# A change to a kernel

A Trainium2 kernel in Tile. Each change is traced through the code before it is run; then its result is given, and at the end why.

## The inputs

From the reference program:

~~~python
D_MODEL = 1024
BATCH = 1
SEQ = 512
DEPTH = 1
DEC_BATCH = 8
DEC_SEQ = 1
PAST_LEN = 2048
PAGE_SIZE = 128
HEAD_DIM = 64
NSA_WIDTH = D_MODEL // 2
NSA_HEADS = NSA_WIDTH // HEAD_DIM
NSA_GROUPS = 2
NSA_REP = NSA_HEADS // NSA_GROUPS
CMP_BLOCK = 32
CMP_STRIDE = 16
CMP_HIDDEN = 128
SEL_BLOCK = 64
SEL_TOPN = 16
WINDOW = 512
FORCE_BONUS = 1.0e4
DIFF_WIDTH = D_MODEL - NSA_WIDTH
DIFF_VDIM = 2 * HEAD_DIM
DIFF_HEADS = DIFF_WIDTH // DIFF_VDIM
MIX_WIDTH = NSA_WIDTH + DIFF_WIDTH
D_FF = ((8 * D_MODEL // 3 + 255) // 256) * 256
CONV_W = 3
ROPE_THETA = 10000.0
Q_BLOCK = 128
RMS_EPS = 1e-6
ATTN_SCALE = 1.0 / math.sqrt(HEAD_DIM)
KV_W = NSA_GROUPS * HEAD_DIM
SPLITS = (NSA_WIDTH, KV_W, KV_W, KV_W, KV_W, KV_W, KV_W, NSA_HEADS * 3,
          DIFF_HEADS * 2 * HEAD_DIM, DIFF_HEADS * 2 * HEAD_DIM, DIFF_WIDTH)
IN_WIDTH = NSA_WIDTH + 6 * KV_W + NSA_HEADS * 3 + 2 * DIFF_HEADS * 2 * HEAD_DIM + DIFF_WIDTH
kernel_name = "nsa_diffattn_parallel_convffn_step"
~~~

The reference program's inputs, by name, type and shape:

~~~text
x_prompt: float32 [1, 512, 1024]
x_sample: float32 [8, 1, 1024]
cache_cmp_k: float32 [1, 160, 128, 2, 64]
cache_cmp_v: float32 [1, 160, 128, 2, 64]
cache_sel_k: float32 [1, 160, 128, 2, 64]
cache_sel_v: float32 [1, 160, 128, 2, 64]
cache_diff_k: float32 [1, 160, 128, 4, 2, 64]
cache_diff_v: float32 [1, 160, 128, 4, 128]
cache_win_k: float32 [1, 8, 512, 2, 64]
cache_win_v: float32 [1, 8, 512, 2, 64]
state_ffn_conv: float32 [1, 8, 2, 5632]
page_table: int32 [8, 16]
attn_norm: float32 [1, 1024]
w_in: float32 [1, 1024, 2840]
cmp_pos_k: float32 [1, 32, 64]
cmp_w1_k: float32 [1, 2048, 128]
cmp_w2_k: float32 [1, 128, 64]
cmp_pos_v: float32 [1, 32, 64]
cmp_w1_v: float32 [1, 2048, 128]
cmp_w2_v: float32 [1, 128, 64]
lambda_q1: float32 [1, 64]
lambda_k1: float32 [1, 64]
lambda_q2: float32 [1, 64]
lambda_k2: float32 [1, 64]
subln_g: float32 [1, 128]
w_out: float32 [1, 1024, 1024]
ffn_norm: float32 [1, 1024]
w_up: float32 [1, 1024, 5632]
conv_w: float32 [1, 3, 5632]
conv_b: float32 [1, 5632]
w_down: float32 [1, 2816, 1024]
final_norm: float32 [1024]
~~~

## The kernel

This version passes the check below. Parts that the changes do not touch are left out, as marked.

~~~python
import numpy as np
import concourse.bacc as bacc
import concourse.bass as bass
import concourse.tile as tile
from concourse import mybir
from concourse.bass_utils import run_bass_kernel_spmd
F32 = mybir.dt.float32
F32R = mybir.dt.float32r
BF16 = mybir.dt.bfloat16
I32 = mybir.dt.int32
AF = mybir.ActivationFunctionType
OP = mybir.AluOpType
# ... lines 13 to 189 left out
        self.t, self.eng, self.of = None, None, None
# ... lines 191 to 206 left out
class Issue:
# ... lines 208 to 234 left out
    def step(self, p):
        up, self.cur = self.cur, p
        try:
            while True:
# ... lines 239 to 246 left out
                elif isinstance(r, float):
# ... lines 248 to 337 left out
def _build(tc, T, plan, last):
    nc = tc.nc
    te, ve, se, ge, sy = nc.tensor, nc.vector, nc.scalar, nc.gpsimd, nc.sync
# ... lines 341 to 348 left out
    def stt(out, a, s, b, o0, o1, **kw):
        ve.scalar_tensor_tensor(out=out, in0=a, scalar=s, in1=b, op0=o0, op1=o1, **kw)
    def tt(eng, out, a, b, op):
        eng.tensor_tensor(out=out, in0=a, in1=b, op=op)
    def ts(eng, out, a, s, op=OP.mult):
        eng.tensor_scalar(out=out, in0=a, scalar1=s, scalar2=None, op0=op)
    def split(hi, lo, src, eng=None):
        act(hi, src)
        sub(eng or ve, lo, src, f32(hi))
    def flat(ap):
        return ap.rearrange("p a b -> p (a b)")
    pend = []
    def tick():
        for g in list(pend):
            try:
                next(g)
            except StopIteration:
                pend.remove(g)
    def chain(gs):
        for g in gs:
            yield from g
    def drain_pend():
        while pend:
            tick()
    def drive(main, side=None, rate=0.0):
        acc = 0.0
        for _ in main:
            tick()
            acc += rate
            while side is not None and acc >= 1.0:
                acc -= 1.0
                if next(side, None) is None:
                    side = None
    PSP = Pool(tc, "PS", space=PSUM)
    ROLE = {"acc": (0, 1, 2, 3), "m": (4, 5), "k": (6, 7), "s": (0, 1, 7, 2), "o": (3,), "v": (6,)}
    turn = dict.fromkeys(ROLE, 0)
    def ps(role):
        b = ROLE[role][turn[role] % len(ROLE[role])]
        turn[role] += 1
        return PSP(f"bank{b}", [128, 512])
    G = Pool(tc, "G")
    cst = G("cst", [128, _CST.shape[1]])
    C = {k: cst[:, o:o + n] for k, (o, n) in _OFF.items()}
    ident = C["ident"]
    nrm = G("nrm", [128, 25])
    ptt = G("ptt", [1, 2 * B * NPAGE], I32)
    lam = G("lam", [128, 8])
    ones = G("ones", [128, 8])
    cm = G("cm", [128, S])
    def whl(n=1028):
        return G("wh", [128, 1028], F32R, 2)[:, :n], G("wl", [128, 1028], F32R, 2)[:, :n]
    raw, prep = {}, {}
    def load_w(pool, key, src, n=1024):
        raw[key] = pool("wr", [128, 1024], F32, 3)
        sy.dma_start(out=raw[key][:, :n], in_=src)
    def prep_w(key, eng=None, n=1024):
        prep[key] = whl(n)
        split(*prep[key], raw[key][:, :n], eng)
    numbers = {}
    def page(dst, src, i):
        k = i - i % 16
        if k not in numbers:
            numbers.clear()
            numbers[k] = nc.values_load_multi_w_load_instructions(
                ptt[0:1, k:k + 16], engines=[mybir.EngineType.SP], min_val=0, max_val=NPOOL - 1,
                skip_runtime_bounds_check_because="entries of the page table")[1]
        sy.dma_start(out=dst, in_=src[bass.ds(numbers[k][i - k], 1)].rearrange("o p f -> (o p) f"))
    def rms(pool, ssq, n, nt=NT):
        ssq = ssq if isinstance(ssq, list) else [ssq]
        p = ps("m")
        blk = [(c, min(128, nt - c)) for c in range(0, nt, 128)]
        nb = len(blk)
        sm = pool("rsm", [128, 4, 5], F32, 2)
        if nt % 128:
            ve.memset(sm, 1.0)
        for j, (c, w) in enumerate(blk):
            for i, s in enumerate(ssq):
                mm(p[:w, j:j + 1], s[:, c:c + w], ones[:, 0:1], i == 0, i == len(ssq) - 1)
        full = sum(w == 128 for _, w in blk)
        for lo, hi, w in ((0, full, 128), (full, nb, blk[-1][1])):
# ... lines 429 to 441 stand in the diff
            q = ps("m")
            for j in range(j0, min(j0 + 4, nb)):
                w = blk[j][1]
                te.transpose(q[:, (j - j0) * 128:(j - j0) * 128 + w],
                             sm[:w, 3, j:j + 1].to_broadcast([w, 128]), ident[:w, :w])
            out.append(q)
        yield out
    A = Pool(tc, "A", side="right")
    qr = [A(f"q{r}", [128, NT]) for r in range(4)]
    dqr = [A(f"dq{r}", [128, NT]) for r in range(4)]
    Qzc = A("Qzc", [128, 2, 4, 32])
    Qzs = A("Qzs", [128, 2, 4, 32])
    Qcn = A("Qcn", [128, 64])
    Qcd = A("Qcd", [128, 4, 32])
    gN = A("gN", [128, 4, 24])
    gB = A("gB", [128, 2, 3])
    gC = A("gC", [64, 3])
    P = Pool(tc, "P", side="right")
    zst = {t: P(f"z{t}", [128, NT]) for t in (T_SK, T_SV, T_WK, T_WV) + T_DK + T_DV}
    Sd = P("Sd", [128, NB + 8])
    Sn = P("Sn", [128, 2])
    fac = P("fac", [128, 16])
    qu = [P(f"qu{r}", [128, NT]) for r in range(4)]
    pch = {kv: P("ph" + kv, [128, 8, 2, 68], F32R) for kv in "kv"}
    Q0 = Pool(tc, "Q0", side="right")
    w1 = {("k", i): (Q0(f"w1h{i}", [128, 8, 128], F32R), Q0(f"w1l{i}", [128, 8, 128], F32R)) for i in range(2)}
    KR = Pool(tc, "KR", side="right")
    NK = 7
    X = Pool(tc, "X")
    xh = X("xh", [128, KT, NT], F32R)
    xl = X("xl", [128, KT, NT], F32R)
    rstd = X("rstd", [128, NT])
    cosT = X("cos", [128, NT])
    sinT = X("sin", [128, NT])
    cst1 = X("cst1", [128, 448])
    lamt = X("lamt", [128, 256])
    pos = X("pos", [128, 2, 8, 2])
    Qzd = X("Qzd", [128, 4, 256])
    Qcu = X("Qcu", [128, 64])
    ORDER = list(T_DQ) + list(T_Q) + [T_G, T_CK, T_CV, T_SK, T_WK] + list(T_DK) + [T_SV, T_WV] + list(T_DV)
    def wsrc(t):
        return T["w_in"][t].rearrange("p k m -> p (k m)")
    ve.memset(ones, 1.0)
    ge.memset(Qzd, 0.0)
    ge.memset(Qcd, 0.0)
    act(lam[:, 0:1], ones[:, 0:1], AF.Exp)
    warm = ps("k")
    for _ in range(5):
        mm(warm[0:32, :], Qzd[:, 0, 0:32], flat(Qzd)[:, 0:512], True, True)
    sy.dma_start(out=nrm, in_=T["norms"])
    xr = {}
    def load_x(k):
        if k % 2 == 0:
            xr[k] = KR("kp", [128, 1040], F32, NK)
            xr[k + 1] = xr[k]
        sy.dma_start(out=xr[k][:, NT * (k % 2):NT * (k % 2) + NT], in_=T["xT"][k])
    t0, t1, t2 = ORDER[:3]
    for t in (t0, t1):
        raw[t] = X("wr", [128, 1024], F32, 3)
        prep[t] = whl(1024)
    halves = [slice(0, 512), slice(512, 1024)]
    load_x(0)
    sy.dma_start(out=raw[t0][:, halves[0]], in_=wsrc(t0)[:, halves[0]])
    load_x(1)
    sy.dma_start(out=raw[t0][:, halves[1]], in_=wsrc(t0)[:, halves[1]])
    for k in range(2, KT):
        load_x(k)
    sy.dma_start(out=raw[t1], in_=wsrc(t1))
    load_w(X, t2, wsrc(t2))
    sy.dma_start(out=ptt, in_=T["pt"])
    sy.dma_start(out=cst, in_=T["cst"])
    sy.dma_start(out=cosT, in_=T["cos"])
    sy.dma_start(out=sinT, in_=T["sin"])
    sy.dma_start(out=cst1, in_=T["cst1"])
    sy.dma_start(out=lamt, in_=T["lam"].to_broadcast([128, 256]))
    sy.dma_start(out=pos.rearrange("p a b c -> p (a b c)"), in_=T["pos"])
    def x_at(k):
        return xr[k][:, NT * (k % 2):NT * (k % 2) + NT]
    def x_parts(k):
        act(xh[:, k], x_at(k), scale=nrm[:, k:k + 1])
        stt(xl[:, k], x_at(k), nrm[:, k:k + 1], f32(xh[:, k]), OP.mult, OP.subtract)
# ... lines 523 to 525 left out
    tt(ge, rstd, x_at(0), x_at(0), OP.mult)
    for k in range(1, 4):
        sq = X("tmp", [128, NT], F32, 2)
        tt(ge, sq, x_at(k), x_at(k), OP.mult)
        tt(ge, rstd, rstd, sq, OP.add)
# ... lines 531 to 539 left out
    for k in range(5, KT):
        sq = X("z", [128, NT], F32, 3)
        act(sq, x_at(k), AF.Square)
        tt(ve, ss2, ss2, sq, OP.add)
    tt(ve, rstd, rstd, ss2, OP.add)
# ... lines 545 to 565 left out
    def f_sub(out, a, b, n):
        return [("dve", tdve(n), lambda: sub(ve, out, a, b)), ("pool", tpool2(n), lambda: sub(ge, out, a, b))]
    def f_copy3(out, in_, n):
        return f_copy(out, in_, n) + [("pool", tcopy(n), lambda: ge.tensor_copy(out=out, in_=in_))]
    def f_copy(out, in_, n):
        return [("act", tact(n), lambda: act(out, in_)), ("dve", tdve2(n), lambda: ve.tensor_copy(out=out, in_=in_))]
    def p_setup():
        def f():
            ve.memset(cm[:, 0:S - 128], 0.0)
            ve.tensor_copy(out=cm[:, S - 128:], in_=cst1[:, 320:448])
            for t in (Qzs, Qzc, Qcn, Qcu):
                ge.memset(t, 0.0)
        yield ("dve", 0.45, f), E("memset")
        def f():
            for j in range(2):
                s = X("lamp", [128, 64])
                stt(s, lamt[:, 128 * j:128 * j + 64], 1.0, lamt[:, 128 * j + 64:128 * j + 128],
# ... lines 583 to 585 left out
        def f():
            tt(ve, lam[:, 4:5], lam[:, 2:3], lam[:, 3:4], OP.subtract)
            ve.tensor_scalar(out=lam[:, 5:6], in0=lam[:, 4:5], scalar1=float(0.8 - 0.6), scalar2=-1.0,
                             op0=OP.add, op1=OP.mult)
            stt(lam[:, 6:7], C["dm"][:, 1:2], lam[:, 5:6], C["dm"][:, 0:1], OP.mult, OP.add)
            ts(ve, lam[:, 7:8], nrm[:, 24:25], float(1.0 - (0.8 - 0.6)))
        yield ("dve", 0.7, f), E("lam")
    def p_cos(z, t, e):
        yield ("pool", tpool2(NT), lambda: tt(ge, t, z, cosT, OP.mult)), e
    def p_rope(z, dst, *sets):
# ... lines 596 to 605 left out
        yield (("dve", tdve(NT), lambda: tt(ve, dst, dst, t, OP.add)), sl.done) + sets
    def p_sample_q(h, z):
# ... lines 608 to 619 left out
        yield ("dve", 0.2, lambda: tt(ve, q[:, 0], q[:, 0], q[:, 1], OP.add)),
# ... lines 621 to 668 left out
    def p_gate(z, done):
        g9 = X("g9", [24, NT])
        yield f_copy(g9, z[32:56], NT),
        yield ("dve", tdve(NT), lambda: tt(ve, z[0:24], z[0:24], g9, OP.add)),
        yield ("act", tact(NT), lambda: act(z[0:24], z[0:24], AF.Tanh, scale=0.5)),
        yield ("dve", tdve2(NT), lambda: ve.tensor_scalar(out=z[0:24], in0=z[0:24], scalar1=0.5, scalar2=0.5,
                                                          op0=OP.mult, op1=OP.add)),
# ... lines 676 to 707 left out
        def f():
            ve.tensor_reduce(out=gB, in_=gt[:, 0:2].rearrange("p a (b c) -> p a c b", c=3), axis=AX.X, op=OP.add)
            ve.tensor_reduce(out=gC, in_=gt[0:64, 2].rearrange("p (b c) -> p c b", c=3), axis=AX.X, op=OP.add)
        yield ("dve", 0.4, f, PS), E("after", T_G)
    def p_chunks(kv, z):
# ... lines 713 to 723 left out
        def f():
            split(h[:, :, 64:66], l[:, :, 64:66], pos[:, "kv".index(kv)])
            ge.memset(f32(pch[kv][:, :, :, 66:68]), 0.0)
# ... lines 727 to 854 left out
    def p_new_scores():
# ... lines 856 to 868 left out
        def f():
            p = box["p"]
            j = X("nj", [128, 8])
            stt(j, p[:, 0:8], 1.0, C["db"], OP.mult, OP.mult, accum_out=Sd[:, NB:NB + 1])
            ve.memset(Sn, NEG)
            for b2 in range(2):
                j = X("nj", [128, 8])
                stt(j[0:32], p[0:32, 8 + 8 * b2:16 + 8 * b2], 1.0, C["nj"][0:32, 8 * b2:8 * b2 + 8], OP.mult, OP.mult,
# ... lines 877 to 879 left out
    def p_diff_softmax():
# ... lines 881 to 888 left out
        def f():
            ve.tensor_reduce(out=fac[:, 11:12], in_=fac[:, 6:11], axis=AX.X, op=OP.add)
# ... lines 891 to 896 left out
    def f_scale(x, s, n):
        return [("dve", tdve2(n), lambda: ts(ve, x, x, s)), ("pool", tpool(n), lambda: ts(ge, x, x, s)),
# ... lines 899 to 970 left out
    def p_stage2():
# ... lines 972 to 980 left out
        def f():
            ge.memset(w2p, 0.0)
            ge.memset(vcp, 0.0)
        yield ("pool", 0.6, f),
        def f():
# ... lines 986 to 988 left out
            ve.tensor_scalar(out=flat(madd), in0=C["mcmp"], scalar1=-NEG, scalar2=NEG, op0=OP.mult, op1=OP.add)
# ... lines 990 to 1012 left out
    def p_split():
        yield E("w", NIN - 1)
        yield E("pg", 0, 0)
        for n, (b, kv, sh) in enumerate(cunits):
            sl = WH.slot()
            yield sl
            def f():
                chl[n] = whl() + (sl,)
                for a in chl[n][:2]:
                    ge.memset(f32(a[:, 1024:1028]), 0.0)
# ... lines 1023 to 1090 left out
    def p_gelu(kv, acc, n, asl, box):
# ... lines 1092 to 1103 left out
        yield ("dve", tdve2(n), lambda: ve.tensor_scalar(out=hy, in0=hy, scalar1=CB, scalar2=CA,
                                                         op0=OP.mult, op1=OP.add)),
        yield ("dve", tdve(n), lambda: tt(ve, hy, hy, hx, OP.mult)),
        yield ("act", tact(n), lambda: act(hy, hy, AF.Tanh)),
        yield ("dve", tdve(n), lambda: stt(hy, hy, 1.0, hx, OP.add, OP.mult)),
# ... lines 1109 to 1146 left out
    def p_group_post(kv, acc, asl):
# ... lines 1148 to 1151 left out
        yield ("dve", 0.22, lambda: tt(ve, gs[:, 1], gs[:, 0], acc[:, 66:132], OP.add), PS), asl.done
# ... lines 1153 to 1177 left out
    def p_cmp(r):
# ... lines 1179 to 1187 left out
        def f():
            s1 = box["s"] = C1("s1", [128, 4, 2, 32], F32, 1)
            tt(ve, s1, box["p"][:, 0:256].rearrange("p (a b c) -> p a b c", b=2, c=32),
               madd[:, :, None, :].to_broadcast([128, 4, 2, 32]), OP.add)
        yield ("dve", tdve(256), f, PS), sl.done
        s1 = box["s"]
        sm = C1("sm", [128, 3, 8], F32, 1)
        yield ("dve", tdve(256), lambda: ve.tensor_reduce(
            out=sm[:, 0], in_=s1.rearrange("p a b c -> p (a b) c"), axis=AX.X, op=OP.max), PS),
        yield ("dve", tdve(256), lambda: tt(ve, s1, s1, bc(sm[:, 0]), OP.subtract)),
        yield ("act", tact(256), lambda: act(s1, s1, AF.Exp, scale=SC)),
        m01 = C["mcmp"].rearrange("p (a b) -> p a b", b=32)[:, :, None, :].to_broadcast([128, 4, 2, 32])
        yield ("pool", tpool2(256), lambda: tt(ge, s1, s1, m01, OP.mult)),
        def f():
            ve.tensor_reduce(out=sm[:, 1], in_=s1.rearrange("p a b c -> p (a b) c"), axis=AX.X, op=OP.add)
            ve.tensor_scalar(out=sm[:, 1], in0=sm[:, 1], scalar1=1e-30, scalar2=None, op0=OP.max)
            ve.reciprocal(out=sm[:, 2], in_=sm[:, 1])
            s2 = sm[:, 2].rearrange("p (a b) -> p a b", b=2)
            tt(ve, s2, s2, gN[:, :, 3 * r:24:12], OP.mult)
        yield ("dve", 1.0, f),
        yield ("pool", tpool2(256), lambda: tt(ge, Pc[:, :, r], s1, bc(sm[:, 2]), OP.mult)), E("Pc", r)
    def p_cmp_sample(b2):
# ... lines 1210 to 1246 left out
        def g():
            ve.memset(sc[:, 0, 32:33], 0.0)
            ve.tensor_reduce(out=sc[:, 0, 0:32], in_=im[:, 0:128].rearrange("p (a b) -> p a b", b=4), axis=AX.X,
                             op=OP.add)
            tt(ve, sc[:, 0, 0:32], sc[:, 0, 0:32], im[:, 4:132:4], OP.add)
            tt(ve, sc[:, 0], sc[:, 0], C["fb"][s], OP.add)
# ... lines 1253 to 1256 left out
        def g():
# ... lines 1258 to 1261 left out
            tt(ve, Sn[0:32, b2:b2 + 1], Sn[0:32, b2:b2 + 1], pn, OP.add)
# ... lines 1263 to 1299 left out
    def p_nsa(b2):
# ... lines 1301 to 1306 left out
        yield ("dve", tdve(512), lambda: tt(ve, v, v, pen[:, b2, :, None].to_broadcast([128, 8, 64]), OP.add)),
# ... lines 1308 to 1336 left out
        yield ("dve", 0.16, lambda: tt(ve, l[:, 0:1], l[:, 0:1], sn, OP.add)),
# ... lines 1338 to 1512 left out
    def p_exp(i, g, qs, box, sl, wslot):
# ... lines 1514 to 1516 left out
        for q in qs:
# ... lines 1518 to 1520 left out
            def f():
                if q == 0 and g == 0:
                    W[i] = at("w", [128, 6, 4], F32, 4)
                ve.tensor_tensor_reduce(out=x, in0=x, in1=cm[:, S - n:], scale=-SC, scalar=3e38, op0=OP.add, op1=OP.min,
# ... lines 1525 to 1535 left out
    def p_scale(i):
        br, r, gs = units[i]
        for g in gs:
# ... lines 1539 to 1551 left out
            for q in range(4):
                n = 128 * (q + 1)
                if br == "d":
                    a, b = PB[i, 0, q][0], PB[i, 1, q][0]
                    yield f_scale(b, w[:, 5, q:q + 1], n),
                    yield (("dve", tdve(n) + 0.1, lambda: stt(a, a, w[:, 4, q:q + 1], b, OP.mult, OP.add)),
# ... lines 1558 to 1643 left out
        sl.done.t, sl.done.eng, sl.done.of = E("pv", i).t, "pe", E("pv", i).of
    oh, ol, low = {}, {}, {}
    def p_finish(i):
# ... lines 1647 to 1670 left out
        def f():
            oh[4 + r] = A(f"dq{r}", [128, NT], F32R)
            ol[4 + r] = P(f"z{T_DK[r]}", [128, NT], F32R)
            stt(box["t"], box["t"], lam[:, 7:8], box["r"][0], OP.mult, OP.mult)
# ... lines 1675 to 1709 left out
    def p_v():
# ... lines 1711 to 1769 left out
        yield (("dve", 0.2, lambda: stt(o2[:, 2], o2[:, 0], lam[:, 7:8], box["r"][0][:, 0:32], OP.mult, OP.mult)),
# ... lines 1771 to 1776 left out
    def p_half(b, vb, sl):
# ... lines 1778 to 1780 left out
        def f():
            ez = box["ez"] = at("ez", [128, 2, 2, 64])
            for x in range(2):
                tt(ve, ez[:, x], v[:, x, 1].rearrange("p (g c) -> p g c", g=2),
                   C["mk8"][:, 2 * b4 + 2 * x:2 * b4 + 2 * x + 2, None].to_broadcast([128, 2, 64]), OP.mult)
                stt(od, v[:, x, 0], C["db"][:, b + x:b + x + 1], od, OP.mult, OP.add)
# ... lines 1787 to 1794 left out
        def f():
            o = osm.rearrange("p (a b) -> p a b", b=8)[:, :, b:b + 2]
            tt(ve, o, o, box["p"][:, 0:8].rearrange("p (a b) -> p b a", b=4), OP.add)
# ... lines 1798 to 1914 left out
    stt_ = F("stt", [128, NP, 2, B, 2])
# ... lines 1916 to 1926 left out
    def wout():
        acc = oacc
        def evac(m, hf):
            c = slice(hf * HC, (hf + 1) * HC)
            tt(ve, xs[m][:, c], acc.pop((m, hf))[:, :HC], xs[m][:, c], OP.add)
        def finish_m(m):
            x = xs[m]
            act(gh[:, m], x, scale=nrm[:, 8 + m:9 + m])
            stt(gl[:, m], x, nrm[:, 8 + m:9 + m], f32(gh[:, m]), OP.mult, OP.subtract)
# ... lines 1936 to 1963 left out
    def sumsq(ss, x, m, store=None):
        if m == 0:
            tt(ge, ss, x, x, OP.mult)
        else:
            q = F("sqf", [128, NT], F32, 1)
            tt(ge, q, x, x, OP.mult)
            tt(ge, ss, q, ss, OP.add)
# ... lines 1971 to 1994 left out
    def up():
# ... lines 1996 to 2003 left out
        for t in range(n):
# ... lines 2005 to 2015 left out
            ge.memset(u[:, 0:2], 0.0)
            us_ = u[:, S + 2:].rearrange("p (b c) -> p b c", c=3)
            ge.tensor_copy(out=us_[:, :, 0:2], in_=stt_[:, j, ab])
# ... lines 2019 to 2046 left out
        pd(1, ge)
    def conv(j, ab, u, us_, us):
# ... lines 2049 to 2051 left out
        ge.tensor_copy(out=pco[:, j, ab], in_=u[:, S:S + 2])
        ge.tensor_copy(out=sco[:, j, ab], in_=us_[:, :, 1:3])
        stt(c, u[:, 1:UW - 1], w[:, 1:2], c, OP.mult, OP.add)
        stt(c, u[:, 0:UW - 2], w[:, 0:1], c, OP.mult, OP.add)
# ... lines 2056 to 2076 left out
    def down():
        for m in range(8):
# ... lines 2079 to 2091 left out
            def add(hf):
                c = cols[hf]
                tt(ve, y[:, m, c], accs[hf][:, :c.stop - c.start], y[:, m, c], OP.add)
            if m < 7:
                for i in range(3 * m, 3 * m + 3):
                    wd(i + 3)
                    if i:
                        pd(i + 1, ge if i % 3 == 0 else ve)
# ... lines 2100 to 2102 left out
                for hf in range(2):
                    add(hf)
# ... lines 2105 to 2109 left out
            for hf in range(2):
# ... lines 2111 to 2114 left out
                add(hf)
                pend.append(finish(hf))
    def finish(hf):
# ... lines 2118 to 2128 left out
        for m in range(8):
# ... lines 2130 to 2132 left out
            stt(y[:, m, c], y[:, m, c], nrm[:, 16 + m:17 + m], q, OP.mult, OP.mult)
# ... lines 2134 to 2159 left out
~~~

## The check

Each version is built for the chip and then run in the instruction-level simulator with its race detector on. The run must end, and the outputs must be finite and agree with the reference within bounds. A version can fail by a data race, a semaphore race, a deadlock, NaN or inf, wrong values, a read of memory that it has not written, or a refusal by the build. The simulator fills memory that was never written with NaN and refuses most reads of bytes that still belong to an earlier tile. Tile gives a tile its slot at its first write; tiles of one tag take their slots in the order in which the code first writes them, while other ready work may be reordered; a deadlock over slots is found when the kernel is built.

## Change 1, to the kernel above

~~~diff
--- before.py
+++ after.py
@@ -429,13 +429,7 @@
             if hi > lo:
                 ve.tensor_scalar(out=sm[:w, 0, lo:hi], in0=p[:w, lo:hi], scalar1=1.0 / n, scalar2=EPS,
                                  op0=OP.mult, op1=OP.add)
-        v, y, t, r = (sm[:, k, :nb] for k in range(4))
-        ve.tensor_scalar(out=y.bitcast(I32), in0=v.bitcast(I32), scalar1=-0.5, scalar2=float(0x5f3759df),
-                         op0=OP.mult, op1=OP.add)
-        for k in range(3):
-            stt(t, y, -0.5, y, OP.mult, OP.mult)
-            tt(ve, t, t, v, OP.mult)
-            stt(r if k == 2 else y, t, 1.5, y, OP.add, OP.mult)
+        ge.tensor_scalar(out=sm[:, 3, :nb], in0=sm[:, 0, :nb], scalar1=0.0, scalar2=-0.5, op0=OP.add, op1=OP.pow)
         yield None
         out = []
         for j0 in range(0, nb, 4):
~~~

### Trace

1. The diff has one hunk, inside `rms`.
   - Removed: the views `v, y, t, r` of `sm` planes 0 to 3, the bit-pattern seed through `bitcast(I32)`, and three Newton rounds on `ve`.
   - Added: one `ge.tensor_scalar` that reads `sm[:, 0, :nb]`, adds 0.0, raises to -0.5 and writes `sm[:, 3, :nb]`.
   - Touched: tag `rsm`, shape `[128, 4, 5]` F32, 2 slots. No tag, PSUM bank, shape or hand-written semaphore changes.

2. What did the old block deliver? The last round, k == 2, writes `r`, which is `sm[:, 3, :nb]`. Each round computes t = -0.5·y·y·v, then (t + 1.5)·y, the Newton step for v^(-1/2). The new line yields (v + 0.0)^(-0.5) in the same plane. With v = 4 both tend to 0.5. The operand order is input, add, pow, so the exponent is -0.5 and not the base. The meaning is unchanged.

3. Are the bytes of plane 0 all written, over 128 partitions? The printed operands span five columns, so nb is at most 5. Take nt = 520 as a trial width: blocks start at 0, 128, 256, 384, 512, with widths 128, 128, 128, 128, 8. Then `full` = 4 and nb = 5. Since 520 % 128 = 8, `ve.memset(sm, 1.0)` fills every plane first. The first copy writes `sm[:128, 0, 0:4]` and the last `sm[:8, 0, 4:5]`. Partitions 8 to 127 of column 4 hold 1.0, and 1.0^(-0.5) is 1.0. With nt a multiple of 128, `full` equals nb, the single copy covers `[:128, 0, 0:nb]`, and the second range is empty. No NaN source remains in plane 0.

4. Planes 1 and 2 now go unwritten when nt is a multiple of 128. Does anything read them? The consumer is `te.transpose(..., sm[:w, 3, j:j + 1].to_broadcast([w, 128]), ident[:w, :w])`, plane 3 only. At j = 4 it reads `sm[:8, 3, 4:5]`, written by the new line. The names `v, y, t, r` do not occur in the printed rest of `rms`, which runs directly to `yield out`. No dangling name.

5. Could the base be zero or negative? Plane 0 is a sum of squares times 1/n plus `EPS`. The products against `ones` are nonnegative and the reference constant is 1e-6, so v is at least about 1e-6 and the result at most about 1000. Finite. The Newton seed approximated this; a direct power should differ only by rounding, though the Trainium skill does not give the accuracy of pow.

6. Does GpSimd touch PSUM here? The PSUM tile `p` is read by `ve.tensor_scalar(... in0=p[:w, lo:hi] ...)`, which stays. The new instruction has both operands in `sm`, an SBUF tile from `pool("rsm", ...)`. The Trainium skill's PSUM page bars GpSimd only from PSUM. F32 on both sides, starts are multiples of 4 bytes, and at most 5 elements per partition. Layout and memory are legal.

7. Is `OP.pow` accepted for this engine? The passing code shows `ge` with `tensor_tensor` and `tensor_scalar` forms, and arithmetic ops only. The Trainium skill does not say which ALU ops GpSimd's `tensor_scalar` takes, nor anything on pow. The engine runs software kernels, so nothing in its description excludes it. No printed line settles this; it stays as residual risk of a build refusal.

8. Ordering: formerly the writes of plane 0 and the reads were both on `ve`. Now the chain is `ve` (memset, copies) to `ge` to `te`. Tile tracks the accesses of `sm` and places the waits: RAW ve to ge on plane 0, WAW of the memset against plane 3, RAW ge to te. Across Q7 cores, core k reads partitions 16k to 16k+15 and writes the same ones, so the stale-read hazard between cores needs a different partition and does not arise.

9. Slot reuse and cycles: `rsm` has 2 slots in a pool; a third `rms` with the same pool waits for the transposes of an earlier one. The new line is issued before `yield None`, where the old `ve` block was, so it depends only on work issued earlier. Its neighbours in the `ge` queue may delay it, but no earlier `ge` instruction can need its result. No cycle appears.

10. Weighing: values, coverage, memory and order close. The riskiest new access is the `ge` read of `sm[:, 0, :nb]` over all partitions, closed by `if nt % 128: ve.memset(sm, 1.0)`. The open point is acceptance of pow on GpSimd. The forecast is a pass, with refusal by the build as the main alternative.

Verdict before the run: it passes the check (chance of passing: 80 in 100).

### Result

The version was refused by the build.

~~~text
AssertionError: tensor_scalar on nc.gpsimd: op0=add and op1=pow must each be one of bypass, add, subtract, mult, max, min, is_equal, is_gt, is_ge, is_le, is_lt, the Pool engine's TENSOR_SCALAR op set (neuron-cc: NCC_IXCG966 "Instruction engine check failed (Pool)"; a bit-vector op pair is a Vector-engine-only form there, NCC_IBIR766). not_equal and the bit-vector ops run on nc.vector.tensor_scalar; divide, pow, mod and abs_max on neither engine's tensor_scalar
  line 2148, in kernel: build(tc, T, plan, k == REHEARSALS)
  line 337, in build: _build(tc, T, plan, last)
  line 905, in _build: next(g)
  line 432, in rms: ge.tensor_scalar(out=sm[:, 3, :nb], in0=sm[:, 0, :nb], scalar1=0.0, scalar2=-0.5, op0=OP.add, op1=OP.pow)
~~~

## Trying a fix

Step 7 of the trace left this open as its residual risk. The message rejects `op1=pow` at line 432, in `rms`; `op0=add` is in the Pool set. It bars `pow` from both engines' `tensor_scalar`, so another engine is no cure. The root must come from `mult` and `add`.

~~~diff
--- before.py
+++ after.py
@@ -430,5 +430,12 @@
                 ve.tensor_scalar(out=sm[:w, 0, lo:hi], in0=p[:w, lo:hi], scalar1=1.0 / n, scalar2=EPS,
                                  op0=OP.mult, op1=OP.add)
-        ge.tensor_scalar(out=sm[:, 3, :nb], in0=sm[:, 0, :nb], scalar1=0.0, scalar2=-0.5, op0=OP.add, op1=OP.pow)
+        v, y, t, r = (sm[:, k, :nb] for k in range(4))
+        ve.tensor_scalar(out=y.bitcast(I32), in0=v.bitcast(I32), scalar1=-0.5, scalar2=float(0x5f3759df),
+                         op0=OP.mult, op1=OP.add)
+        for k in range(3):
+            tt(ge, t, y, y, OP.mult)
+            tt(ge, t, t, v, OP.mult)
+            ge.tensor_scalar(out=t, in0=t, scalar1=-0.5, scalar2=1.5, op0=OP.mult, op1=OP.add)
+            tt(ge, r if k == 2 else y, t, y, OP.mult)
         yield None
         out = []
~~~

The three rounds stay on `ge` as the change wanted, with `mult` and `add` only; the seed keeps its proven integer form on `ve`. Each round still gives (1.5 - 0.5·y·y·v)·y, differing by rounding at most. All planes are SBUF, and every `ge` operand starts at partition 0, so each Q7 core reads its own partitions. The remaining risk is the new crossing from `ve` to `ge` to `te`, which Tile orders; no tag or slot is added. Chance of passing: 90 in 100.

The patched version passed the check.

The run confirms the seed on `ve` with three `mult`/`add` rounds on `ge` for the check; it was not run on a chip. The patch removes the refused op but gives up the single direct power, brings back the seed on `ve` and the three Newton rounds, and keeps only the move of the rounds to `ge`. "The three rounds stay on `ge` as the change wanted" is false: the rounds ran on `ve` before the change, and the change had no rounds. "Another engine is no cure" holds only for `tensor_scalar` with `pow` on the two engines that the message names. "The root must come from `mult` and `add`" goes too far: the message limits `tensor_scalar` and leaves other instruction forms open. No other printed line uses `OP.pow`.

## Why change 1 failed

The rule that decides is the builder's own: each ALU op of a `tensor_scalar` on GpSimd has to belong to a fixed set for that engine and form, tested when the instruction is created, before any scheduling. Shapes, values and order play no part. Before the change the root came from a `mult`/`add` seed and three Newton rounds on `ve`, so no power op was needed.

On a chip. The build refuses this version, so no program exists and nothing reaches a chip.

The trace in hindsight. Step 7 went wrong. It asked the right question, "Is `OP.pow` accepted for this engine?", and saw that the passing code shows `ge` with arithmetic ops only. It then argued that the engine "runs software kernels, so nothing in its description excludes it", taking a missing prohibition for permission, and step 10 forecast a pass with refusal as the alternative. The printed `ge.tensor_scalar` use, through `ts(ge, x, x, s)`, multiplies, and the removed block built this root without a power op. That hints at the refusal; the op list stands in the message alone.

Step 8 rests on core k and partitions 16k to 16k+15; the operands start at partition 0, so that map fits here, as it does for the rounds on `ge` in the patched version.

To carry over. When a change moves arithmetic to another engine or brings in an ALU op that the kernel did not use in that instruction, check the triple of engine, instruction form and op against the builder's op set. A refusal of one form settles that form alone, and silence about an op is not permission for it.
